# A change to a kernel

A Trainium2 kernel in raw Bass for eight cores. Each change is traced through the code before it is run; then its result is given, and at the end why.

## The inputs

From the reference program:

~~~python
D_MODEL = 1024
BATCH = 4
SEQ = 8192
DEPTH = 1
ATTN_HEADS = 8
HEAD_DIM = 64
ATTN_QK_WIDTH = ATTN_HEADS * 2 * HEAD_DIM
ATTN_V_WIDTH = ATTN_HEADS * 2 * HEAD_DIM
ATTN_WIDTH = ATTN_V_WIDTH
CONV_WIDTH = D_MODEL
CONV_K = 3
N_BRANCHES = 2
NUM_BUCKETS = 32
MAX_DISTANCE = 128
Q_BLOCK = 128
DEEPNORM_ALPHA = (2.0 * DEPTH) ** 0.25
DEEPNORM_BETA = (8.0 * DEPTH) ** -0.25
LN_EPS = 1e-5
RMS_EPS = 1e-5
NEG_INF = -1e30
IN_WIDTHS = [ATTN_QK_WIDTH, ATTN_QK_WIDTH, ATTN_V_WIDTH, ATTN_WIDTH,
             CONV_WIDTH, CONV_WIDTH, CONV_WIDTH, CONV_WIDTH]
IN_SPLITS = [int(s) for s in np.cumsum(IN_WIDTHS)[:-1]]
IN_TOTAL = int(sum(IN_WIDTHS))
kernel_name = "hybrid_diffattn_shortconv_gated_merge"
def setup_inputs(seed: int = 0) -> dict:
    key = jax.random.key(seed)
    ks = jax.random.split(key, 24)
    f32 = jnp.float32
    d = D_MODEL
    x = jax.random.normal(ks[0], (BATCH, SEQ, d), f32)
    c = jax.random.normal(ks[1], (BATCH, d), f32)
    w_ada = jax.random.normal(ks[2], (DEPTH, d, 3 * d), f32) * (d ** -0.5) * 0.1
    b_ada = jax.random.normal(ks[3], (DEPTH, 3 * d), f32) * 0.02
    col_scale = [1.0, 1.0, DEEPNORM_BETA, 1.0, 1.0, 1.0, DEEPNORM_BETA, 1.0]
    pieces = [jax.random.normal(kk, (DEPTH, d, wdt), f32) * (d ** -0.5) * sc
              for kk, wdt, sc in zip(jax.random.split(ks[4], len(IN_WIDTHS)), IN_WIDTHS, col_scale)]
    w_in = jnp.concatenate(pieces, axis=-1)
    lambda_q1 = jax.random.normal(ks[5], (DEPTH, HEAD_DIM), f32) * 0.1
    lambda_k1 = jax.random.normal(ks[6], (DEPTH, HEAD_DIM), f32) * 0.1
    lambda_q2 = jax.random.normal(ks[7], (DEPTH, HEAD_DIM), f32) * 0.1
    lambda_k2 = jax.random.normal(ks[8], (DEPTH, HEAD_DIM), f32) * 0.1
    subln_gain = 1.0 + 0.02 * jax.random.normal(ks[9], (DEPTH, 2 * HEAD_DIM), f32)
    rel_bias = jax.random.normal(ks[10], (NUM_BUCKETS, ATTN_HEADS), f32) * 0.3
    conv_w = jax.random.normal(ks[11], (DEPTH, CONV_K, CONV_WIDTH), f32) * (CONV_K ** -0.5)
    w_branch = jax.random.normal(ks[12], (DEPTH, N_BRANCHES, ATTN_WIDTH, d), f32) * (ATTN_WIDTH ** -0.5) * DEEPNORM_BETA
    w_gate = jax.random.normal(ks[13], (DEPTH, d, N_BRANCHES * d), f32) * (d ** -0.5)
    b_gate = jax.random.normal(ks[14], (DEPTH, N_BRANCHES * d), f32) * 0.1
    w_out = jax.random.normal(ks[15], (DEPTH, d, d), f32) * (d ** -0.5) * DEEPNORM_BETA
    ln_gain = 1.0 + 0.02 * jax.random.normal(ks[16], (DEPTH, d), f32)
    ln_bias = 0.02 * jax.random.normal(ks[17], (DEPTH, d), f32)
    return {"x": x, "c": c, "w_ada": w_ada, "b_ada": b_ada, "w_in": w_in,
            "lambda_q1": lambda_q1, "lambda_k1": lambda_k1, "lambda_q2": lambda_q2, "lambda_k2": lambda_k2,
            "subln_gain": subln_gain, "rel_bias": rel_bias, "conv_w": conv_w, "w_branch": w_branch,
            "w_gate": w_gate, "b_gate": b_gate, "w_out": w_out, "ln_gain": ln_gain, "ln_bias": ln_bias}
~~~

## The kernel

This version passes the check below. Parts that the changes do not touch are left out, as marked.

~~~python
import math
from contextlib import ExitStack
import numpy as np
import concourse.bass as bass
import concourse.mybir as mybir
from concourse.bass_utils import run_bass_kernel_spmd
F32 = mybir.dt.float32
BF16 = mybir.dt.bfloat16
ALU = mybir.AluOpType
AF = mybir.ActivationFunctionType
AX = mybir.AxisListType
D = 1024
S = 8192
NCORES = 8
LN_EPS = 1e-5
RMS_EPS = 1e-5
LAMBDA_INIT = 0.8 - 0.6 * math.exp(0.0)
ALPHA = 2.0 ** 0.25
NF = 512
class _Op:
    __slots__ = ("eng", "fn", "dma", "deps", "need", "sem", "val", "prev", "idx")
class Sched:
    NP = 12
    def __init__(self, nc, es):
        self.nc = nc
        self.es = es
        self.sem = {}
        self.cnt = {}
# ... lines 29 to 33 left out
        self.waited = {}
        self.ops = []
        self.n = 0
        self.fam = {}
        self.alias = {}
        self.touched = set()
    @staticmethod
    def family(k):
        return (k if isinstance(k, str) else k[0]).rstrip("0123456789")
    def add(self, eng, fn, reads=(), writes=(), dma=False):
        op = _Op()
        op.eng, op.fn, op.dma = eng, fn, dma
        op.need, op.sem, op.val, op.prev = False, None, None, 0
        op.idx = self.n
        self.n += 1
        cand = []
        wset = set(writes)
        for k in reads:
            if k in wset:
                continue
            w = self.lastw.get(k)
            if w is not None:
                cand.append(w)
        for k in wset:
            w = self.lastw.get(k)
            if w is not None:
                cand.append(w)
            cand.extend(self.readers.get(k, ()))
        for k in list(reads) + list(wset):
            if k in self.touched:
                continue
            self.touched.add(k)
            f = self.family(k)
            self.fam.setdefault(f, []).append(k)
            for g in self.alias.get(f, ()):
                for k2 in self.fam.get(g, ()):
                    w = self.lastw.get(k2)
                    if w is not None:
                        cand.append(w)
                    cand.extend(self.readers.get(k2, ()))
        latest = {}
        deps = []
        seen = set()
        for d in cand:
            if id(d) in seen:
                continue
            seen.add(id(d))
            if d.dma:
                deps.append(d)
                continue
            if d.eng == "pe" and eng == "pe" and not dma:
                continue
            cur = latest.get(d.eng)
            if cur is None or d.idx > cur.idx:
                latest[d.eng] = d
        for d in latest.values():
            d.need = True
            deps.append(d)
        op.deps = deps
        for k in wset:
            self.lastw[k] = op
            self.readers[k] = []
        for k in reads:
            if k not in wset:
                self.readers.setdefault(k, []).append(op)
        self.ops.append(op)
        return op
    def dma(self, eng, out, in_, reads=(), writes=()):
        return self.add(eng, lambda e: e.dma_start(out=out, in_=in_), reads, writes, dma=True)
    def _pool(self, q):
        if q not in self.dpool:
            self.dpool[q] = [self.es.enter_context(self.nc.semaphore(f"d_{q}_{i}")) for i in range(self.NP)]
            self.dval[q] = [0] * self.NP
            self.dcnt[q] = 0
        return self.dpool[q]
    def run(self):
        nc = self.nc
        ops, self.ops = self.ops, []
        for op in ops:
            if op.dma:
                pool = self._pool(op.eng)
                i = self.dcnt[op.eng]
                self.dcnt[op.eng] += 1
                slot = i % self.NP
                op.sem = pool[slot]
                op.prev = self.dval[op.eng][slot]
                self.dval[op.eng][slot] += 16
                op.val = self.dval[op.eng][slot]
            elif op.need:
                if op.eng not in self.sem:
                    self.sem[op.eng] = self.es.enter_context(nc.semaphore(f"s_{op.eng}"))
                    self.cnt[op.eng] = 0
                self.cnt[op.eng] += 1
                op.sem = self.sem[op.eng]
# ... lines 128 to 132 left out
        def mk(e):
            def body(eng):
                waited = sched.waited.setdefault(e, {})
                for op in by.get(e, ()):
                    w = {}
                    for d in op.deps:
                        if d.val is None:
                            continue
                        k = id(d.sem)
                        if k not in w or w[k][1] < d.val:
                            w[k] = (d.sem, d.val)
                    if op.dma and op.prev > 0:
                        k = id(op.sem)
                        if k not in w or w[k][1] < op.prev:
                            w[k] = (op.sem, op.prev)
                    for k, (sem, val) in w.items():
                        if waited.get(k, 0) < val:
                            eng.wait_ge(sem, val)
                            waited[k] = val
                    ins = op.fn(eng)
                    if op.dma:
                        ins.then_inc(op.sem, 16)
                    elif op.need:
                        ins.then_inc(op.sem, 1)
                if e in sched.dpool:
                    for slot, sem in enumerate(sched.dpool[e]):
                        v = sched.dval[e][slot]
                        k = id(sem)
                        if v > 0 and waited.get(k, 0) < v:
                            eng.wait_ge(sem, v)
                            waited[k] = v
            return body
# ... lines 165 to 170 left out
class Mem:
    def __init__(self, nc, sc):
        self.nc, self.sc = nc, sc
        self.cur = 0
        self.dead = []
    class Scope:
        def __init__(self, mem):
            self.mem = mem
        def __enter__(self):
            self.es = ExitStack()
            self.base = self.mem.cur
            self.live = []
            return self
        def __exit__(self, *a):
            self.mem.dead += self.live
            self.mem.cur = self.base
            self.es.close()
        def __call__(self, name, shape, dt=F32):
# ... lines 189 to 200 left out
            return self.es.enter_context(m.nc.sbuf_tensor(name, list(shape), dt))
    def scope(self):
        return Mem.Scope(self)
def MM(out, lhsT, rhs, start=True, stop=True):
    return lambda e: e.matmul(out, lhsT, rhs, start=start, stop=stop)
def TR(out, in_, idn):
    return lambda e: e.transpose(out, in_, idn)
def ACTV(out, in_, func, bias=None, scale=None):
    kw = {}
    if bias is not None:
        kw["bias"] = bias
    if scale is not None:
        kw["scale"] = scale
    return lambda e: e.activation(out, in_, func, **kw)
def TT(out, in0, in1, op):
    return lambda e: e.tensor_tensor(out, in0, in1, op)
def TS(out, in0, s1, s2, op0, op1=None):
    if op1 is None:
        return lambda e: e.tensor_scalar(out, in0, s1, None, op0)
    return lambda e: e.tensor_scalar(out, in0, s1, s2, op0, op1)
def STT(out, in0, scalar, in1, op0, op1):
    return lambda e: e.scalar_tensor_tensor(out, in0, scalar, in1, op0, op1)
def CP(out, in_):
    return lambda e: e.tensor_copy(out, in_)
def MSET(out, v):
    return lambda e: e.memset(out, v)
def build_nc():
    nc = bass.Bass("TRN2", target_bir_lowering=False)
    def din(name, shape, dt=F32):
        return nc.dram_tensor(name, list(shape), dt, kind="ExternalInput").ap()
# ... lines 231 to 253 left out
    out = nc.dram_tensor("out", [4096, D], F32, kind="ExternalOutput").ap()
    skind = "Internal"
    kT_scr = nc.dram_tensor("kT_scr", [8, 128, S], BF16, kind=skind).ap()
    v_scr = nc.dram_tensor("v_scr", [8, 128, 64, 130], BF16, kind=skind).ap()
    qT_scr = nc.dram_tensor("qT_scr", [8, 128, 4096], BF16, kind=skind).ap()
    uT_scr = nc.dram_tensor("uT_scr", [8, 128, 8, 512], BF16, kind=skind).ap()
    o_scr = nc.dram_tensor("o_scr", [4096, D], BF16, kind=skind).ap()
    ya_scr = nc.dram_tensor("ya_scr", [8, 128, 8, 512], BF16, kind=skind).ap()
    yc_scr = nc.dram_tensor("yc_scr", [8, 128, 8, 512], BF16, kind=skind).ap()
    fp_scr_t = nc.dram_tensor("fp_scr", [8, NF], F32, kind=skind)
    fp_scr = fp_scr_t.ap()
    with ExitStack() as es:
        sc = Sched(nc, es)
        mem = Mem(nc, sc)
        PS = [es.enter_context(nc.psum_tensor(f"ps{i}", [128, 1024], F32)) for i in range(4)]
        PSB = [p.bitcast(BF16) for p in PS]
        def bk(i, h=None):
            if h is None:
                return [("ps", i, 0), ("ps", i, 1)]
            return [("ps", i, h)]
        def pv(b, n=512):
            return PS[b[0]][:, b[1] * 512: b[1] * 512 + n]
        psrot = [4]
        def next_bank():
            i = psrot[0] % 8
            psrot[0] += 1
            return (i // 2, i % 2)
        ev = [0]
        def evac(out_ap, in_ap, reads, writes, scale=None, bias=None):
            ev[0] += 1
            if ev[0] % 2 == 0:
                if scale is None:
                    sc.add("dve", CP(out_ap, in_ap), reads=reads, writes=writes)
                elif bias is None:
                    sc.add("dve", TS(out_ap, in_ap, scale, None, ALU.mult), reads=reads, writes=writes)
                else:
                    sc.add("dve", TS(out_ap, in_ap, scale, bias, ALU.mult, ALU.add), reads=reads, writes=writes)
            else:
                if scale is None:
                    sc.add("act", ACTV(out_ap, in_ap, AF.Copy), reads=reads, writes=writes)
                elif bias is None:
                    sc.add("act", ACTV(out_ap, in_ap, AF.Copy, scale=scale), reads=reads, writes=writes)
                else:
                    sc.add("act", ACTV(out_ap, in_ap, AF.Identity, bias=bias, scale=scale), reads=reads, writes=writes)
        def bn(out_ap, in_ap, reads, writes):
            sc.add("dve", lambda e: e.bn_stats(out_ap, in_ap), reads=reads, writes=writes)
        def bna(out_ap, in_ap, reads, writes):
            sc.add("dve", lambda e: e.bn_aggr(out_ap, in_ap), reads=reads, writes=writes)
        def wsrc(w, c0, n=256):
            return w[:, c0:c0 + n].rearrange("(k p) c -> p k c", p=128)
        sp_ = es.enter_context(mem.scope())
# ... lines 305 to 311 left out
        gain08 = sp_("gain08", [128, 128])
        uTh = sp_("uTh", [128, 8, 128], BF16)
        hmask = sp_("hmask", [128, 128])
        TPb = sp_("TPb", [128, 8, 4, 64], BF16)
# ... lines 316 to 318 left out
        QORD = [0, 11, 1, 10, 2, 9, 3, 15, 4, 14, 5, 13, 6, 12, 7, 8]
        UORD = [x_ for y_ in range(8) for x_ in (15 - y_, y_)]
        with mem.scope() as sba:
# ... lines 322 to 337 left out
            with mem.scope() as sb0:
# ... lines 339 to 351 left out
                def ld_x(t):
                    s = t % 2
                    sc.dma("sp", xt[s][:], x_kv[t * 512:(t + 1) * 512, :].rearrange("(a p) d -> p a d", p=128),
                           writes=[("xt", s)])
# ... lines 356 to 359 left out
                def ld_ada(k):
                    sc.dma("sp", ringf[k % 4], w_ada[k * 128:(k + 1) * 128, 0:2048], writes=ringk[k % 4])
# ... lines 362 to 365 left out
                def pump_wa(n):
                    for _ in range(n):
                        if wq_a:
                            dst_, key_, base_, c0_ = wq_a.pop(0)
                            s_ = ctr[0] % 2
                            ctr[0] += 1
                            sc.dma("sp", stg[s_][:], wsrc(w_in, base_ + c0_), writes=[("stgA", s_)])
                            if s_ == 0:
                                sc.add("act", ACTV(dst_[:, :, c0_:c0_ + 256], stg[s_][:], AF.Copy), reads=[("stgA", s_)],
                                       writes=[(key_, c0_ // 256)])
                            else:
                                sc.add("dve", CP(dst_[:, :, c0_:c0_ + 256], stg[s_][:]), reads=[("stgA", s_)],
                                       writes=[(key_, c0_ // 256)])
# ... lines 379 to 406 left out
                sc.add("act", ACTV(fps[:], PS[2][0:8, 0:NF], AF.Exp, bias=nrb[:, 0:1]), reads=["nrb"],
                       writes=bk(2, 0) + ["fps"])
                sc.dma("act", fp_scr, fps[:], reads=["fps"], writes=["fp_scr"])
                for hf in range(2):
                    for dl in range(2):
                        sc.dma("act", TPf[64 * hf:64 * hf + 64, :, dl, :],
                               bass.AP(fp_scr_t, hf * 256 + 128 * (1 - dl), [[1, 64], [NF, 8], [1, 64]]),
                               reads=["fp_scr"], writes=[("TPf", hf, dl)])
                def ln_stats(s):
                    for a in range(4):
                        for hh in range(2):
                            bn(stats[s][:, a, hh * 6:(hh + 1) * 6], xt[s][:, a, hh * 512:(hh + 1) * 512],
                               [("xt", s)], [("stats", s, a, hh)])
                        bna(mv[s][:, a, :], stats[s][:, a, :], [("stats", s, a, 0), ("stats", s, a, 1)], [("mv", s, a)])
                    sc.add("dve", TS(rstd[s][:], mv[s][:, :, 1], LN_EPS, None, ALU.add),
                           reads=[("mv", s, a) for a in range(4)], writes=[("rstd", s)])
                    sc.add("pool", TT(rstd[s][:], rstd[s][:], mhalf[:, 0:4], ALU.pow), reads=["mhalf"],
                           writes=[("rstd", s)])
                    for a in range(4):
                        sc.add("dve", TS(xn[s][:, a, :], xt[s][:, a, :], mv[s][:, a, 0:1], rstd[s][:, a:a + 1],
                                         ALU.subtract, ALU.mult),
                               reads=[("xt", s), ("mv", s, a), ("rstd", s)], writes=[("xn", s, a)])
                ln_stats(0)
                for k in range(8):
                    for cb in range(4):
                        sc.add("pe", MM(PS[cb // 2][:, (cb % 2) * 512:(cb % 2 + 1) * 512], crep[:, k, :],
                                        ringf[k % 4][:, cb * 512:(cb + 1) * 512], start=(k == 0), stop=(k == 7)),
                               reads=ringk[k % 4] + ["crep"], writes=bk(cb // 2, cb % 2))
                    if k < 4:
                        ld_ada(k + 4)
                    if k in (0, 1):
                        pump_wa(1)
                for i in range(2):
                    sc.add("dve", TT(prod[:], PS[i][:].rearrange("p (b x) -> p b x", b=8),
                                     bass.AP(ident_f, 0, [[128, 128], [0, 8], [1, 128]]), ALU.mult),
                           reads=["ident_f"], writes=bk(i) + ["prod"])
                    sc.add("dve", (lambda o_, i_: lambda e: e.reduce_sum(o_, i_, AX.X))(modc[:, 8 * i:8 * i + 8], prod[:]),
                           reads=["prod"], writes=[("modc", i)])
                    sc.add("dve", TT(modc[:, 8 * i:8 * i + 8], modc[:, 8 * i:8 * i + 8], bac[:, 8 * i:8 * i + 8], ALU.add),
                           reads=["bac"], writes=[("modc", i)])
                sc.add("dve", TS(scale1[:], modc[:, 8:16], 1.0, None, ALU.add), reads=[("modc", 1)], writes=["scale1"])
                mk_ = [("modc", 0), "scale1"]
                pump_wa(2)
                ld_x(1)
                sc.add("dve", MSET(TPb[:, :, 0, :], 0.0), writes=["TPb0"])
                sc.add("dve", MSET(TPb[:, :, 3, :], 1.0), writes=["TPb3"])
            qsb = sba("qsb", [128, 8, 512], BF16)
            vsb = [sba(f"vsb{i}", [128, 4, 8, 130], BF16) for i in range(2)]
            def ln_uT(s):
                for dmc in range(8):
                    b = next_bank()
                    for a in range(4):
                        sc.add("pe", TR(PSB[b[0]][:, b[1] * 1024 + a * 128: b[1] * 1024 + (a + 1) * 128],
                                        xn[s][:, a, dmc * 128:(dmc + 1) * 128], ident[:]),
                               reads=[("xn", s, a), "ident"], writes=bk(*b))
                    evac(uT[s][:, dmc, :], PSB[b[0]][:, b[1] * 1024: b[1] * 1024 + 512],
                         reads=mk_, writes=bk(*b) + [("uT", s, dmc)],
                         scale=scale1[:, dmc:dmc + 1], bias=modc[:, dmc:dmc + 1])
            KT, VT, QT = [None, None], [None, None], [None, None]
            def load_piece(h, pc):
                hs = h % 2
                sc.dma("sp", QT[hs][:, pc * 1024:(pc + 1) * 1024], qT_scr[h][:, pc * 1024:(pc + 1) * 1024],
                       reads=[("qT_scr", 2 * pc), ("qT_scr", 2 * pc + 1)], writes=[("QT", hs, pc)])
                sc.dma("sp", KT[hs][:, pc * 2048:(pc + 1) * 2048], kT_scr[h][:, pc * 2048:(pc + 1) * 2048],
                       reads=[("kT_scr", t) for t in range(4 * pc, 4 * pc + 4)], writes=[("KT", hs, pc)])
                sc.dma("sp", VT[hs][:, pc * 16:(pc + 1) * 16, :], v_scr[h][:, pc * 16:(pc + 1) * 16, :],
                       reads=[("v_scr", t, a) for t in range(4 * pc, 4 * pc + 4) for a in range(4)],
                       writes=[("VT", hs, pc)])
# ... lines 475 to 551 left out
            with mem.scope() as sbh:
# ... lines 553 to 556 left out
                for hh in range(2):
                    bn(sth[:, hh * 6:(hh + 1) * 6], xh[:, hh * 512:(hh + 1) * 512], ["xh"], [("sth", hh)])
                bna(mvh[:], sth[:], [("sth", 0), ("sth", 1)], ["mvh"])
                sc.add("dve", TS(rsh[:], mvh[:, 1:2], LN_EPS, None, ALU.add), reads=["mvh"], writes=["rsh"])
                sc.add("pool", TT(rsh[:], rsh[:], mhalf[:, 0:1], ALU.pow), reads=["mhalf"], writes=["rsh"])
                a_tile(12)
                sc.add("dve", TS(xhn[:], xh[:], mvh[:, 0:1], rsh[:, 0:1], ALU.subtract, ALU.mult),
                       reads=["xh", "mvh", "rsh"], writes=["xhn"])
                a_tile(13)
                for dmc in range(8):
                    b = next_bank()
                    sc.add("pe", TR(PSB[b[0]][:, b[1] * 1024: b[1] * 1024 + 128], xhn[:, dmc * 128:(dmc + 1) * 128],
                                    ident[:]),
                           reads=["xhn", "ident"], writes=bk(*b))
                    evac(uTh[:, dmc, :], PSB[b[0]][:, b[1] * 1024: b[1] * 1024 + 128], reads=mk_,
                         writes=bk(*b) + [("uTh", dmc)], scale=scale1[:, dmc:dmc + 1], bias=modc[:, dmc:dmc + 1])
                a_tile(14)
            a_last = a_tile
        s1 = es.enter_context(mem.scope())
        wX = s1("wX", [128, 32768], BF16)
        wXv = wX[:].rearrange("p (k c) -> p k c", k=8)
        uTc = [s1(f"uTc{i}", [128, 8, 512], BF16) for i in range(2)]
        stgW = s1("stgW", [128, 8, 256])
        with mem.scope() as sbb:
            KT[0] = sbb("KT0", [128, S], BF16)
            VT[0] = sbb("VT0", [128, 64, 130], BF16)
            QT[0] = sbb("QT0", [128, 4096], BF16)
            NPB = 7
            PB = [sbb(f"PB{i}", [128, 2, 2, 256], BF16) for i in range(NPB)]
            for fam_, old_ in (("KT", ("xt",)), ("VT", ("xt", "stgA")), ("QT", ("stgA",))):
                assert sc.alias[fam_] == set(old_), (fam_, sc.alias[fam_])
            for pc in range(3):
                load_piece(0, pc)
            a_last(15)
            load_piece(0, 3)
            QT[1] = sbb("QT1", [128, 4096], BF16)
            KT[1] = sbb("KT1", [128, S], BF16)
            VT[1] = sbb("VT1", [128, 64, 130], BF16)
            NE = 4
            RL = [sbb(f"RL{i}", [128, 2, 2]) for i in range(NE)]
            NR = [sbb(f"NR{i}", [128, 2]) for i in range(NE)]
            T2 = [sbb(f"TX{i}", [128, 2, 128]) for i in range(NE)]
            XO = [sbb(f"XO{i}", [128, 2, 128]) for i in range(NE)]
            BS = [sbb(f"BS{i}", [128, 2, 6]) for i in range(NE)]
            MV = [sbb(f"MV{i}", [128, 2, 2]) for i in range(NE)]
            MQ = [sbb(f"MQ{i}", [128, 2]) for i in range(NE)]
            ON = [sbb(f"ON{i}", [128, 2, 128], BF16) for i in range(NE)]
            LAG = 2
            units = []
            post = {}
            strip = 0
            for h in range(8):
                for jj in (QORD if h == 0 else UORD):
                    for u in range(2 * jj + 2):
                        units.append((h, jj, u, strip))
                    last = len(units) - 1
                    for n_, nm in ((2, "x"), (3, "b"), (4, "o")):
                        post.setdefault(last + LAG + n_ - 1, []).append((nm, h, jj, strip))
                    strip += 1
            NU = len(units)
            def stage1(n):
                h, jj, u, st = units[n]
                s = n % 2
                hs = h % 2
                c0 = 128 if u == 2 * jj + 1 else 0
                qs = slice(jj * 256 + c0, (jj + 1) * 256)
                for a in range(2):
                    kb = 2 * u + a
                    for m in range(2):
                        rows = slice(64 * m, 64 * m + 64)
                        sc.add("pe", MM(PS[s][:, m * 512 + a * 256 + c0:m * 512 + a * 256 + 256],
                                        KT[hs][rows, kb * 128:(kb + 1) * 128], QT[hs][rows, qs]),
                               reads=[("KT", hs, kb // 16), ("QT", hs, jj // 4)], writes=bk(s, m))
            def stage2(n):
                h, jj, u, st = units[n]
                s = n % 2
                if jj == 14 and u == 4 and h + 1 < 8:
                    for pc in range(4):
                        load_piece(h + 1, pc)
                p = n % NPB
                pk = [("PB", p)]
                c0 = 128 if u == 2 * jj + 1 else 0
                src = PS[s][:].rearrange("p (m a x) -> p m a x", m=2, a=2)
                dst = PB[p][:].rearrange("p a m x -> p m a x")
                sc.add("act", ACTV(dst[:, :, :, c0:256], src[:, :, :, c0:256], AF.Exp), reads=[], writes=bk(s) + pk)
                tk = ["TPb", "TPb0", "TPb3"]
                if u == 2 * jj - 1:
                    tab = bass.AP(TPb, h * 256 + 128, [[2048, 128], [0, 2], [1, 64]])
                    o_ = PB[p][:, 1, :, 0:64]
                    sc.add("dve", TT(o_, o_, tab, ALU.mult), reads=tk, writes=pk)
                elif u >= 2 * jj:
                    w = 192 if u == 2 * jj else 128
                    tab = bass.AP(TPb, h * 256 + 64, [[2048, 128], [-64, 2], [0, 2], [1, w]])
                    o_ = PB[p][:, :, :, c0:c0 + w]
                    sc.add("dve", TT(o_, o_, tab, ALU.mult), reads=tk, writes=pk)
            def pvmm(n):
                h, jj, u, st = units[n]
                hs, p, e = h % 2, n % NPB, 2 + st % 2
                for c in range(2):
                    if c == 0 and u == 2 * jj + 1:
                        continue
                    for m in range(2):
                        for a in range(2):
                            kb = 2 * u + a
                            sc.add("pe", MM(PS[e][:, c * 512 + m * 129:c * 512 + m * 129 + 129],
                                            PB[p][:, a, m, c * 128:(c + 1) * 128], VT[hs][:, kb, 0:129],
                                            start=(kb == 0 and m == 0), stop=(m == 1 and kb == 4 * jj + 1 + 2 * c)),
                                   reads=[("PB", p), ("VT", hs, kb // 16)], writes=bk(e, c))
            def finish(nm, h, jj, st):
                e = st % NE
                pe_ = 2 + st % 2
                acc = [[PS[pe_][:, c * 512 + m * 129:c * 512 + m * 129 + 129] for m in range(2)] for c in range(2)]
                if nm == "x":
                    dens = bass.AP(PS[pe_], 128, [[1024, 128], [512, 2], [129, 2]])
                    sc.add("dve", (lambda o_, i_: lambda en: en.reciprocal(o_, i_))(RL[e][:], dens),
                           reads=[], writes=bk(pe_) + [("RL", e)])
                    sc.add("dve", TS(NR[e][:], RL[e][:, :, 1], neglam[:, 0:1], None, ALU.mult),
                           reads=[("RL", e), "neglam"], writes=[("NR", e)])
                    for c in range(2):
                        sc.add("dve", TS(T2[e][:, c, :], acc[c][1][:, 0:128], NR[e][:, c:c + 1], None, ALU.mult),
                               reads=[("NR", e)], writes=bk(pe_, c) + [("TX", e, c)])
                        sc.add("dve", STT(XO[e][:, c, :], acc[c][0][:, 0:128], RL[e][:, c, 0:1], T2[e][:, c, :],
                                          ALU.mult, ALU.add),
                               reads=[("RL", e), ("TX", e, c)], writes=bk(pe_, c) + [("XO", e, c)])
                elif nm == "b":
                    for c in range(2):
                        bn(BS[e][:, c, :], XO[e][:, c, :], [("XO", e, c)], [("BS", e, c)])
                        bna(MV[e][:, c, :], BS[e][:, c, :], [("BS", e, c)], [("MV", e, c)])
                    sc.add("dve", STT(MQ[e][:], MV[e][:, :, 0], 1.0, MV[e][:, :, 0], ALU.mult, ALU.mult),
                           reads=[("MV", e, 0), ("MV", e, 1)], writes=[("MQ", e)])
                    sc.add("dve", STT(MQ[e][:], MQ[e][:], RMS_EPS, MV[e][:, :, 1], ALU.add, ALU.add),
                           reads=[("MV", e, 0), ("MV", e, 1)], writes=[("MQ", e)])
                    sc.add("pool", TT(MQ[e][:], MQ[e][:], mhalf[:, 0:2], ALU.pow), reads=["mhalf"], writes=[("MQ", e)])
                elif nm == "o":
                    for c in range(2):
                        sc.add("dve", STT(ON[e][:, c, :], XO[e][:, c, :], MQ[e][:, c:c + 1], gain08[:], ALU.mult, ALU.mult),
                               reads=[("XO", e, c), ("MQ", e), "gain08"], writes=[("ON", e, c)])
                    sc.dma("sp", o_scr[jj * 256:(jj + 1) * 256, h * 128:(h + 1) * 128].rearrange("(c p) d -> p c d", c=2),
                           ON[e][:], reads=[("ON", e, 0), ("ON", e, 1)], writes=[("o_scr", jj // 2, h, jj % 2)])
            xq = list(range(16))
            def x_cast(i):
                sc.add("dve", CP(wXv[:, :, i * 256:(i + 1) * 256], stgW[:]), reads=["stgW"], writes=[("wX", i)])
            def x_load(i):
                sc.dma("sp", stgW[:], wsrc(w_in, 4096 + i * 256), writes=["stgW"])
            def ld_u(j):
                sc.dma("sp", uTc[j % 2][:], uT_scr[j], reads=[("uT_scr", j)], writes=[("uTc", j % 2)])
            stage1(0)
            stage1(1)
            for n in range(NU + LAG + 12):
                if n < NU:
                    stage2(n)
                if 0 <= n - LAG < NU:
                    pvmm(n - LAG)
                if n + 2 < NU:
                    stage1(n + 2)
                for f_ in post.get(n, []):
                    finish(*f_)
                if n >= 200 and (n - 200) % 100 == 0 and (n - 200) // 100 <= 16:
                    i = (n - 200) // 100
                    if i > 0:
                        x_cast(i - 1)
                    if i < 16:
                        x_load(i)
                if n in (1900, 1950):
                    ld_u((n - 1900) // 50)
        s2 = es.enter_context(mem.scope())
        wza = s2("wza", [128, 8, 1024], BF16)
        W1 = s2("Wa", [128, 8, 4, 512], BF16)
        oT = s2("oT", [128, 4, D], BF16)
        psrot[0] = 0
        def mm8(b, w3, wkey, rhs_list, rkeys, n=512):
            for k in range(8):
                sc.add("pe", MM(pv(b, n), w3(k), rhs_list[k], start=(k == 0), stop=(k == 7)),
                       reads=rkeys + [wkey], writes=bk(*b))
        def wxc(c0):
            return (lambda k: wXv[:, k, c0:c0 + 128]), ("wX", c0 // 256)
        y_blocks = [(wza[:, :, i * 256:(i + 1) * 256], ("wza", i), w_in, 3072 + i * 256) for i in range(4)]
        srcs = [(w_gate, 0), (w_gate, 1024), (w_branch[0], 0), (w_branch[1], 0)]
        for i in range(2):
            for ty in range(4):
                y_blocks.append((W1[:, :, ty, i * 256:(i + 1) * 256], ("Wa", ty, i), srcs[ty][0], srcs[ty][1] + i * 256))
        def ld_o(j):
            sc.dma("sp", oT[:], o_scr[j * 512:(j + 1) * 512, :].rearrange("(a p) c -> p a c", p=128),
                   reads=[("o_scr", j, h, o) for h in range(8) for o in range(2)], writes=["oT"])
# ... lines 741 to 750 left out
            def halo(cb):
                b1 = next_bank()
                mm8(b1, *wxc(1024 + cb * 128), hl, hk, n=128)
                b2 = next_bank()
                mm8(b2, *wxc(2048 + cb * 128), hl, hk, n=128)
                sc.add("dve", TT(vh[:, cb, :], pv(b1, 128), hmask[:], ALU.mult), reads=["hmask"],
                       writes=bk(*b1) + [("vh", cb)])
                sc.add("dve", TT(vh[:, cb, :], pv(b2, 128), vh[:, cb, :], ALU.mult), reads=[],
                       writes=bk(*b2) + [("vh", cb)])
# ... lines 760 to 838 left out
            def z_load():
                if nld[0] < len(z_blocks):
                    q = nld[0]
                    nld[0] += 1
                    sc.dma("sp", stgs[q % 3], wsrc(z_blocks[q][2], z_blocks[q][3]), writes=[stgk[q % 3]])
# ... lines 844 to 856 left out
            def ld_c(j):
                sc.dma("sp", yc[:], yc_scr[j], reads=[("yc_scr", j)], writes=["ycy"])
# ... lines 859 to 944 left out
def _bucket(n):
    if n < 16:
        return n
    v = np.log(np.float32(n) / np.float32(16.0)) / np.float32(math.log(128 / 16)) * np.float32(16.0)
    return min(16 + int(np.float32(v)), 31)
# ... lines 950 to 1011 left out
def out_rows(core):
    return np.arange(S).reshape(64, 2, 64)[:, core % 2].reshape(-1)
_NC_CACHE = {}
def kernel(**inputs):
    if "nc" not in _NC_CACHE:
        _NC_CACHE["nc"] = build_nc()
    nc = _NC_CACHE["nc"]
    maps = make_in_maps(inputs)
    res = run_bass_kernel_spmd(nc, maps, core_ids=list(range(NCORES)))
    outp = np.empty((4, S, D), np.float32)
    for core in range(NCORES):
        b, half = core // 2, core % 2
        o = np.asarray(res.results[core]["out"]).reshape(64, 64, D)
        outp[b].reshape(64, 2, 64, D)[:, half] = o
    return outp
~~~

## The check

Each version is built for the chip and then run in the instruction-level simulator with its race detector on. The run must end, and the outputs must be finite and agree with the reference within bounds. A version can fail by a data race, a semaphore race, a deadlock, NaN or inf, wrong values, a read of memory that it has not written, or a refusal by the build. The simulator fills memory that was never written with NaN and refuses most reads of bytes that still belong to an earlier tile. The race detector takes semaphore waits and drains, with what follows from them, as order. Queue order serves between TensorE's matmuls and transposes, except in the row-tile case below; on another engine it does not order a compute instruction's write after an earlier compute instruction's read, whatever the distance. It also counts as data races, when nothing orders them, two engines on one PSUM bank and 32-partition quadrant, reads included; two matmuls from different row tiles of one tiling mode into one bank and quadrant; and two Pool instructions in which different Q7 cores both read or both write the same 16 partitions, the cores being counted from each operand's start partition. A wait on an engine's compute instruction covers its earlier compute instructions. Most reads of SBUF or PSUM bytes last written under another tensor's name are refused, padding included.

## Change 1, to the kernel above

~~~diff
--- before.py
+++ after.py
@@ -265,8 +265,10 @@
     with ExitStack() as es:
         sc = Sched(nc, es)
         mem = Mem(nc, sc)
-        PS = [es.enter_context(nc.psum_tensor(f"ps{i}", [128, 1024], F32)) for i in range(4)]
-        PSB = [p.bitcast(BF16) for p in PS]
+        PSA = es.enter_context(nc.psum_tensor("ps", [128, 4096], F32))
+        PSAB = PSA.bitcast(BF16)
+        PS = [PSA[:, i * 1024:(i + 1) * 1024] for i in range(4)]
+        PSB = [PSAB[:, i * 2048:(i + 1) * 2048] for i in range(4)]
         def bk(i, h=None):
             if h is None:
                 return [("ps", i, 0), ("ps", i, 1)]
@@ -437,7 +439,7 @@
                     if k in (0, 1):
                         pump_wa(1)
                 for i in range(2):
-                    sc.add("dve", TT(prod[:], PS[i][:].rearrange("p (b x) -> p b x", b=8),
+                    sc.add("dve", TT(prod[:], PS[i].rearrange("p (b x) -> p b x", b=8),
                                      bass.AP(ident_f, 0, [[128, 128], [0, 8], [1, 128]]), ALU.mult),
                            reads=["ident_f"], writes=bk(i) + ["prod"])
                     sc.add("dve", (lambda o_, i_: lambda e: e.reduce_sum(o_, i_, AX.X))(modc[:, 8 * i:8 * i + 8], prod[:]),
@@ -581,8 +583,8 @@
             KT[0] = sbb("KT0", [128, S], BF16)
             VT[0] = sbb("VT0", [128, 64, 130], BF16)
             QT[0] = sbb("QT0", [128, 4096], BF16)
-            NPB = 7
-            PB = [sbb(f"PB{i}", [128, 2, 2, 256], BF16) for i in range(NPB)]
+            NPB = 5
+            PB = [sbb(f"PB{i}", [128, 1600], BF16) for i in range(NPB)]
             for fam_, old_ in (("KT", ("xt",)), ("VT", ("xt", "stgA")), ("QT", ("stgA",))):
                 assert sc.alias[fam_] == set(old_), (fam_, sc.alias[fam_])
             for pc in range(3):
@@ -592,95 +594,124 @@
             QT[1] = sbb("QT1", [128, 4096], BF16)
             KT[1] = sbb("KT1", [128, S], BF16)
             VT[1] = sbb("VT1", [128, 64, 130], BF16)
-            NE = 4
+            NE = 3
             RL = [sbb(f"RL{i}", [128, 2, 2]) for i in range(NE)]
             NR = [sbb(f"NR{i}", [128, 2]) for i in range(NE)]
-            T2 = [sbb(f"TX{i}", [128, 2, 128]) for i in range(NE)]
-            XO = [sbb(f"XO{i}", [128, 2, 128]) for i in range(NE)]
+            AC = [sbb(f"AC{i}", [128, 2, 258]) for i in range(NE)]
             BS = [sbb(f"BS{i}", [128, 2, 6]) for i in range(NE)]
             MV = [sbb(f"MV{i}", [128, 2, 2]) for i in range(NE)]
             MQ = [sbb(f"MQ{i}", [128, 2]) for i in range(NE)]
             ON = [sbb(f"ON{i}", [128, 2, 128], BF16) for i in range(NE)]
             LAG = 2
+            for i in range(NPB):
+                sc.add("pool", MSET(PB[i][:, 0:64], 0.0), writes=[("PB", i)])
+            POS3 = {(0, 0): 0, (1, 0): 256, (0, 1): 512, (1, 1): 768, (2, 0): 1024, (2, 1): 1280}
+            ORD3 = [(0, 0), (0, 1), (1, 0), (2, 1), (2, 0), (1, 1)]
+            POSD = {(0, 0): 0, (1, 0): 256, (3, 0): 448, (0, 1): 512, (1, 1): 768, (3, 1): 960, (2, 0): 1024, (2, 1): 1152}
+            ORDD = [(0, 0), (0, 1), (2, 0), (1, 1), (1, 0), (2, 1), (3, 0), (3, 1)]
             units = []
             post = {}
             strip = 0
             for h in range(8):
                 for jj in (QORD if h == 0 else UORD):
-                    for u in range(2 * jj + 2):
-                        units.append((h, jj, u, strip))
+                    nb = 4 * jj
+                    sizes = [3] * (nb // 3) if nb % 3 == 0 else (
+                        [3] * (nb // 3) + [2] if nb % 3 == 2 else [3] * (nb // 3 - 1) + [2, 2])
+                    k0 = 0
+                    for u, sz_ in enumerate(sizes):
+                        units.append((h, jj, u, strip, k0, sz_))
+                        k0 += sz_
+                    units.append((h, jj, len(sizes), strip, k0, 4))
                     last = len(units) - 1
-                    for n_, nm in ((2, "x"), (3, "b"), (4, "o")):
-                        post.setdefault(last + LAG + n_ - 1, []).append((nm, h, jj, strip))
+                    for n_, nm in ((0, "a"), (1, "x"), (2, "b"), (3, "o")):
+                        post.setdefault(last + LAG + n_, []).append((nm, h, jj, strip))
                     strip += 1
             NU = len(units)
+            def piece(jj, k0, nb, i, m):
+                x0 = 64 * i if nb == 4 else 0
+                return (POSD if nb == 4 else POS3)[i, m], x0, 256 - x0
             def stage1(n):
-                h, jj, u, st = units[n]
+                h, jj, u, st, k0, nb = units[n]
                 s = n % 2
                 hs = h % 2
-                c0 = 128 if u == 2 * jj + 1 else 0
-                qs = slice(jj * 256 + c0, (jj + 1) * 256)
-                for a in range(2):
-                    kb = 2 * u + a
-                    for m in range(2):
-                        rows = slice(64 * m, 64 * m + 64)
-                        sc.add("pe", MM(PS[s][:, m * 512 + a * 256 + c0:m * 512 + a * 256 + 256],
-                                        KT[hs][rows, kb * 128:(kb + 1) * 128], QT[hs][rows, qs]),
-                               reads=[("KT", hs, kb // 16), ("QT", hs, jj // 4)], writes=bk(s, m))
+                for i, m in (ORDD if nb == 4 else [o_ for o_ in ORD3 if o_[0] < nb]):
+                    kb = k0 + i
+                    pos, x0, w = piece(jj, k0, nb, i, m)
+                    rows = slice(64 * m, 64 * m + 64)
+                    bnk = 3 * s + pos // 512
+                    sc.add("pe", MM(PSA[:, 1536 * s + pos:1536 * s + pos + w],
+                                    KT[hs][rows, kb * 128:(kb + 1) * 128],
+                                    QT[hs][rows, jj * 256 + x0:(jj + 1) * 256]),
+                           reads=[("KT", hs, kb // 16), ("QT", hs, jj // 4)], writes=bk(bnk // 2, bnk % 2))
             def stage2(n):
-                h, jj, u, st = units[n]
+                h, jj, u, st, k0, nb = units[n]
                 s = n % 2
-                if jj == 14 and u == 4 and h + 1 < 8:
+                if jj == 14 and u == 3 and h + 1 < 8:
                     for pc in range(4):
                         load_piece(h + 1, pc)
                 p = n % NPB
                 pk = [("PB", p)]
-                c0 = 128 if u == 2 * jj + 1 else 0
-                src = PS[s][:].rearrange("p (m a x) -> p m a x", m=2, a=2)
-                dst = PB[p][:].rearrange("p a m x -> p m a x")
-                sc.add("act", ACTV(dst[:, :, :, c0:256], src[:, :, :, c0:256], AF.Exp), reads=[], writes=bk(s) + pk)
+                w = {2: 1024, 3: 1536, 4: 1280}[nb]
+                bw = [k_ for b_ in range(3 * s, 3 * s + (w + 511) // 512) for k_ in bk(b_ // 2, b_ % 2)]
+                sc.add("act", ACTV(PB[p][:, 64:64 + w], PSA[:, 1536 * s:1536 * s + w], AF.Exp), reads=[], writes=bw + pk)
                 tk = ["TPb", "TPb0", "TPb3"]
-                if u == 2 * jj - 1:
+                if nb < 4 and k0 + nb == 4 * jj:
+                    ps0 = 64 + POS3[nb - 1, 0]
+                    dm = POS3[nb - 1, 1] - POS3[nb - 1, 0]
                     tab = bass.AP(TPb, h * 256 + 128, [[2048, 128], [0, 2], [1, 64]])
-                    o_ = PB[p][:, 1, :, 0:64]
+                    o_ = bass.AP(PB[p], ps0, [[1600, 128], [dm, 2], [1, 64]])
                     sc.add("dve", TT(o_, o_, tab, ALU.mult), reads=tk, writes=pk)
-                elif u >= 2 * jj:
-                    w = 192 if u == 2 * jj else 128
-                    tab = bass.AP(TPb, h * 256 + 64, [[2048, 128], [-64, 2], [0, 2], [1, w]])
-                    o_ = PB[p][:, :, :, c0:c0 + w]
+                elif nb == 4:
+                    tab = bass.AP(TPb, h * 256 + 64, [[2048, 128], [0, 2], [0, 2], [1, 128]])
+                    o_ = bass.AP(PB[p], 64, [[1600, 128], [512, 2], [256, 2], [1, 128]])
+                    sc.add("dve", TT(o_, o_, tab, ALU.mult), reads=tk, writes=pk)
+                    tab = bass.AP(TPb, h * 256 + 64, [[2048, 128], [0, 2], [1, 128]])
+                    o_ = bass.AP(PB[p], 64 + 1024, [[1600, 128], [128, 2], [1, 128]])
+                    sc.add("dve", TT(o_, o_, tab, ALU.mult), reads=tk, writes=pk)
+                    tab = bass.AP(TPb, h * 256 + 64, [[2048, 128], [0, 2], [1, 64]])
+                    o_ = bass.AP(PB[p], 64 + 448, [[1600, 128], [512, 2], [1, 64]])
                     sc.add("dve", TT(o_, o_, tab, ALU.mult), reads=tk, writes=pk)
             def pvmm(n):
-                h, jj, u, st = units[n]
-                hs, p, e = h % 2, n % NPB, 2 + st % 2
+                h, jj, u, st, k0, nb = units[n]
+                hs, p = h % 2, n % NPB
                 for c in range(2):
-                    if c == 0 and u == 2 * jj + 1:
-                        continue
-                    for m in range(2):
-                        for a in range(2):
-                            kb = 2 * u + a
-                            sc.add("pe", MM(PS[e][:, c * 512 + m * 129:c * 512 + m * 129 + 129],
-                                            PB[p][:, a, m, c * 128:(c + 1) * 128], VT[hs][:, kb, 0:129],
+                    for i in range(nb):
+                        if nb == 4 and c == 0 and i > 1:
+                            continue
+                        kb = k0 + i
+                        for m in range(2):
+                            pos, x0, w = piece(jj, k0, nb, i, m)
+                            q0 = 64 + pos + c * 128 - x0
+                            if x0 == c * 128 + 64:
+                                lhs = bass.AP(PB[p], 0, [[1600, 128], [64 + pos, 2], [1, 64]])
+                            else:
+                                lhs = PB[p][:, q0:q0 + 128]
+                            sc.add("pe", MM(PS[3][:, c * 512 + m * 129:c * 512 + m * 129 + 129], lhs, VT[hs][:, kb, 0:129],
                                             start=(kb == 0 and m == 0), stop=(m == 1 and kb == 4 * jj + 1 + 2 * c)),
-                                   reads=[("PB", p), ("VT", hs, kb // 16)], writes=bk(e, c))
+                                   reads=[("PB", p), ("VT", hs, kb // 16)], writes=bk(3, c))
             def finish(nm, h, jj, st):
                 e = st % NE
-                pe_ = 2 + st % 2
-                acc = [[PS[pe_][:, c * 512 + m * 129:c * 512 + m * 129 + 129] for m in range(2)] for c in range(2)]
-                if nm == "x":
-                    dens = bass.AP(PS[pe_], 128, [[1024, 128], [512, 2], [129, 2]])
+                if nm == "a":
+                    for c in range(2):
+                        sc.add("dve", CP(AC[e][:, c, :], PS[3][:, c * 512:c * 512 + 258]), reads=[],
+                               writes=bk(3, c) + [("AC", e, c)])
+                elif nm == "x":
+                    dens = bass.AP(AC[e], 128, [[516, 128], [258, 2], [129, 2]])
                     sc.add("dve", (lambda o_, i_: lambda en: en.reciprocal(o_, i_))(RL[e][:], dens),
-                           reads=[], writes=bk(pe_) + [("RL", e)])
+                           reads=[("AC", e, 0), ("AC", e, 1)], writes=[("RL", e)])
                     sc.add("dve", TS(NR[e][:], RL[e][:, :, 1], neglam[:, 0:1], None, ALU.mult),
                            reads=[("RL", e), "neglam"], writes=[("NR", e)])
                     for c in range(2):
-                        sc.add("dve", TS(T2[e][:, c, :], acc[c][1][:, 0:128], NR[e][:, c:c + 1], None, ALU.mult),
-                               reads=[("NR", e)], writes=bk(pe_, c) + [("TX", e, c)])
-                        sc.add("dve", STT(XO[e][:, c, :], acc[c][0][:, 0:128], RL[e][:, c, 0:1], T2[e][:, c, :],
+                        sc.add("dve", TS(AC[e][:, c, 129:257], AC[e][:, c, 129:257], NR[e][:, c:c + 1], None, ALU.mult),
+                               reads=[("NR", e)], writes=[("AC", e, c)])
+                    for c in range(2):
+                        sc.add("dve", STT(AC[e][:, c, 0:128], AC[e][:, c, 0:128], RL[e][:, c, 0:1], AC[e][:, c, 129:257],
                                           ALU.mult, ALU.add),
-                               reads=[("RL", e), ("TX", e, c)], writes=bk(pe_, c) + [("XO", e, c)])
+                               reads=[("RL", e)], writes=[("AC", e, c)])
                 elif nm == "b":
                     for c in range(2):
-                        bn(BS[e][:, c, :], XO[e][:, c, :], [("XO", e, c)], [("BS", e, c)])
+                        bn(BS[e][:, c, :], AC[e][:, c, 0:128], [("AC", e, c)], [("BS", e, c)])
+                    for c in range(2):
                         bna(MV[e][:, c, :], BS[e][:, c, :], [("BS", e, c)], [("MV", e, c)])
                     sc.add("dve", STT(MQ[e][:], MV[e][:, :, 0], 1.0, MV[e][:, :, 0], ALU.mult, ALU.mult),
                            reads=[("MV", e, 0), ("MV", e, 1)], writes=[("MQ", e)])
@@ -689,8 +720,8 @@
                     sc.add("pool", TT(MQ[e][:], MQ[e][:], mhalf[:, 0:2], ALU.pow), reads=["mhalf"], writes=[("MQ", e)])
                 elif nm == "o":
                     for c in range(2):
-                        sc.add("dve", STT(ON[e][:, c, :], XO[e][:, c, :], MQ[e][:, c:c + 1], gain08[:], ALU.mult, ALU.mult),
-                               reads=[("XO", e, c), ("MQ", e), "gain08"], writes=[("ON", e, c)])
+                        sc.add("dve", STT(ON[e][:, c, :], AC[e][:, c, 0:128], MQ[e][:, c:c + 1], gain08[:], ALU.mult, ALU.mult),
+                               reads=[("AC", e, c), ("MQ", e), "gain08"], writes=[("ON", e, c)])
                     sc.dma("sp", o_scr[jj * 256:(jj + 1) * 256, h * 128:(h + 1) * 128].rearrange("(c p) d -> p c d", c=2),
                            ON[e][:], reads=[("ON", e, 0), ("ON", e, 1)], writes=[("o_scr", jj // 2, h, jj % 2)])
             xq = list(range(16))
@@ -711,14 +742,14 @@
                     stage1(n + 2)
                 for f_ in post.get(n, []):
                     finish(*f_)
-                if n >= 200 and (n - 200) % 100 == 0 and (n - 200) // 100 <= 16:
-                    i = (n - 200) // 100
+                if n >= 140 and (n - 140) % 66 == 0 and (n - 140) // 66 <= 16:
+                    i = (n - 140) // 66
                     if i > 0:
                         x_cast(i - 1)
                     if i < 16:
                         x_load(i)
-                if n in (1900, 1950):
-                    ld_u((n - 1900) // 50)
+                if n in (1270, 1303):
+                    ld_u((n - 1270) // 33)
         s2 = es.enter_context(mem.scope())
         wza = s2("wza", [128, 8, 1024], BF16)
         W1 = s2("Wa", [128, 8, 4, 512], BF16)
~~~

### Trace

1. The hunks, in order.
 - PSUM: one tensor `ps` [128, 4096] F32. `PS[i]` and `PSB[i]` become slices of it.
 - `prod`: `PS[i]` loses one `[:]`.
 - `PB`: 7 buffers of 1024 bf16 become 5 of 1600.
 - Epilogue: `NE` 4 to 3. `T2`/`XO` give way to `AC` [128, 2, 258] F32.
 - Pool memsets columns 0..63 of each `PB`. `POS3`/`ORD3`/`POSD`/`ORDD` place the score pieces.
 - Units hold 2, 3 or 4 key blocks. `post` gains stage "a".
 - `stage1` writes `PSA` at 1536*s + pos, so banks 3s..3s+2.
 - `stage2`: one flat exp, then mask multiplies through `bass.AP`.
 - `pvmm` accumulates only into `PS[3]`, banks 6 and 7, partly with a two-run stationary operand.
 - `finish` copies to `AC` first and works in SBUF.
 - The weight casts and `ld_u` move to 140+66i and 1270/1303.

2. PSUM size and views. 4096 fp32 is 16 KiB per partition, all eight banks, the same as four tensors of 4 KiB. `PS[1]` starts at column 1024, bank 2, and `bk(1, 0)` names that bank. The bf16 slice `i*2048` is the same byte offset. `PS[i].rearrange(...)` acts on an AP. The views and keys agree.

3. SBUF size. `PB` grows from 14336 to 16000 bytes, +1664. `T2` plus `XO` were 4*2048 = 8192, and `AC` is 3*2064 = 6192, -2000. The smaller epilogue buffers lose a copy each too. The total shrinks.

4. Units. For jj=0, `nb=0` gives `sizes=[]`, then one unit (k0=0, nb=4). For jj=1, 4%3==1 gives [2,2], then the diagonal at k0=4. For jj=2, 8%3==2 gives [3,3,2], then k0=8. For jj=15, twenty units of 3, then k0=60, the last block being 63. Non-diagonal counts for jj 1..15 sum to 165. Adding 16 makes 181 per head, so NU=1448. The last cast falls at 140+66*16=1196 and `ld_u` at 1270 and 1303, all inside the loop.

5. Does exp read a PSUM column that was never written? With nb=4, bank 0 of the set gets 0..255, 256..447 and 448..511. Bank 1 gets the same at 512. The third gets 1024..1151 and 1152..1279, and the width read is 1280. With nb=3, six pieces of 256 fill 1536. With nb=2, four fill 1024. No hole is left, and no piece crosses a bank.

6. Masks. `TPb` slot 0 is zero and slot 3 is one. The old block i used table column 64-64i+x. At x0=64i that is column 64, and after 128 columns it reaches slot 3. For i=0 and 1 the offsets 64+{0,256,512,768} match steps 512/256. For i=2 they are 1088 and 1216. For i=3 they are 512 and 1024. The block before the diagonal uses column 128, 64 wide, with dm 256 for nb=3 and 512 for nb=2. The multiplies are right.

7. The two-run operand of `pvmm`. For i=1, c=0, x0=64: the first run is columns 0..63, the memset zeros, and the second starts at 64+pos. For i=3, c=1, x0=192: the same. Who writes the zeros? The Pool `MSET` under key ("PB", i), and exp's write of that key draws a dependency on it. For i=1, c=1, q0 = 64+256+128-64 = 384, ending at 511, inside the piece. Step 64+pos is a free-dimension step, as a TensorE operand may have. This closes.

8. Accumulator, now single. `start` holds only for kb=0, m=0, first in each of banks 6 and 7. Both m groups share the bank with disjoint columns 0..128 and 129..257, so the second overwrites where its bits are clear. Stage "a" is posted at last+LAG, after `pvmm(last)` in that trip. The next strip's matmul writes `bk(3, c)` and takes the DVE copy as a dependency. Column 257 is written, since 2*129=258. The last post is at NU-1+2+3 = 1452, below NU+14. All row contractions here are 128 deep. No fault.

9. `AC` order. "x" reads both halves for `dens` (columns 128 and 257 of each 258), then scales 129..256 in place and combines into 0..127. Each writes key ("AC", e, c), and the reciprocal is a recorded reader, so the DVE semaphore waits follow. Column 257 is not overwritten by 129:257. This closes.

10. `stage1` and banks across sets. s=0 uses banks 0..2, s=1 banks 3..5, and accumulation 6..7. `bw` names every bank exp reads, so ScalarE and TensorE never share one unordered. Between two sets this closes.

11. Inside one set: do two row tiles meet in one bank? The operands are `KT[hs][rows, ...]` with `rows = slice(64 * m, 64 * m + 64)`. So m=0 starts at partition 0 and m=1 at partition 64, both 64 deep. The Trainium skill's page "TensorE: Matmul & The Clock Gate" says the row tile follows from where the operands start in SBUF, and that different row groups run concurrently. The old code wrote at `m * 512`, one bank per m.

12. New positions. Bank 0 of a set holds only m=0 and bank 1 only m=1. The third bank holds (2,0) at 1024 with (2,1) at 1280 in `POS3`, or at 1152 in `POSD`. That bank receives both row tiles, on all 128 output partitions, hence all four quadrants. The columns are disjoint, but the page "PSUM — Partial Sum Buffer" says two TensorE writes from different row tiles of one tiling mode into one bank and quadrant collide, and software must synchronise them.

13. Does anything order the pair? `add` contains `if d.eng == "pe" and eng == "pe" and not dma: continue`, so the shared key `bk(bnk // 2, bnk % 2)` yields no semaphore wait. In `ORD3`, (2,1) and (2,0) are adjacent. In `ORDD`, (2,0) and (2,1) have (1,1) and (1,0) between them, which add no wait on the first. Completion order of matmuls does not help: the check excepts row tiles from TensorE queue order. The finding stands.

14. First occurrence. Unit 0 is h=0, jj=0, k0=0, nb=4. `stage1(0)` writes PSA[:, 1024:1152] from rows 0..63 and PSA[:, 1152:1280] from rows 64..127, both in bank 2. Every diagonal and every three-block unit repeats it.

15. Weighing. Layout, masks, zero padding and space hold up in the printed lines. The mixed third bank is unordered on every schedule and is met at the first attention unit. The forecast is a data race reported as two row tiles writing one PSUM bank. Omitted lines such as `a_tile` and `__call__` do not alter that pair.

Verdict before the run: it fails with a data race (chance of passing: 4 in 100).

### Result

The version was refused by the build.

~~~text
AssertionError: matmul: the stationary operand (lhsT) lowers to [[1600, 128], [320, 2], [1, 64]], which must be a [K, M] pattern with exactly one free dimension (got 3 dims including the partition dim); slice or rearrange lhsT so its free dims merge (the compiler back end: "RHS AP can only have one free dimension")
  line 974, in build_nc: sc.run()
  line 166, in run: block.tensor(mk("pe"))
  line 152, in body: ins = op.fn(eng)
  line 205, in <lambda>: return lambda e: e.matmul(out, lhsT, rhs, start=start, stop=stop)
~~~

## Trying a fix

The build refuses `lhsT` [[1600, 128], [320, 2], [1, 64]]: 1600 is a `PB` row; 320 = 64 + 256 is `64 + pos` for i=1, m=0, c=0; 2 and 64 are runs and length. `bass.AP(PB[p], 0, ...)` sets it off: zeros and piece never merge into one free dimension, so step 7 erred; i=3, c=1 repeats it. This repair uses 128 contiguous columns: x0 becomes 128 * (i // 2), and `TPb` columns 0..63 zero the first 64 within the existing multiplies; the PB pad memset then goes. The message hides steps 12 to 14's race: bank three mixes partitions 0 and 64, and `add` drops PE dependencies. Three banks cannot separate six 256-column pieces by m, so the second row tile needs a wait or an explicit drain after the first; the patch waits on the first's semaphore.

~~~diff
--- before.py
+++ after.py
@@ -604,10 +604,8 @@
             ON = [sbb(f"ON{i}", [128, 2, 128], BF16) for i in range(NE)]
             LAG = 2
-            for i in range(NPB):
-                sc.add("pool", MSET(PB[i][:, 0:64], 0.0), writes=[("PB", i)])
             POS3 = {(0, 0): 0, (1, 0): 256, (0, 1): 512, (1, 1): 768, (2, 0): 1024, (2, 1): 1280}
             ORD3 = [(0, 0), (0, 1), (1, 0), (2, 1), (2, 0), (1, 1)]
-            POSD = {(0, 0): 0, (1, 0): 256, (3, 0): 448, (0, 1): 512, (1, 1): 768, (3, 1): 960, (2, 0): 1024, (2, 1): 1152}
-            ORDD = [(0, 0), (0, 1), (2, 0), (1, 1), (1, 0), (2, 1), (3, 0), (3, 1)]
+            POSD = {(0, 0): 0, (1, 0): 256, (0, 1): 512, (1, 1): 768, (2, 0): 1024, (3, 0): 1152, (2, 1): 1280, (3, 1): 1408}
+            ORDD = [(0, 0), (0, 1), (2, 0), (3, 0), (1, 0), (1, 1), (2, 1), (3, 1)]
             units = []
             post = {}
@@ -629,5 +627,5 @@
             NU = len(units)
             def piece(jj, k0, nb, i, m):
-                x0 = 64 * i if nb == 4 else 0
+                x0 = 128 * (i // 2) if nb == 4 else 0
                 return (POSD if nb == 4 else POS3)[i, m], x0, 256 - x0
             def stage1(n):
@@ -635,4 +633,5 @@
                 s = n % 2
                 hs = h % 2
+                third = None
                 for i, m in (ORDD if nb == 4 else [o_ for o_ in ORD3 if o_[0] < nb]):
                     kb = k0 + i
@@ -640,8 +639,13 @@
                     rows = slice(64 * m, 64 * m + 64)
                     bnk = 3 * s + pos // 512
-                    sc.add("pe", MM(PSA[:, 1536 * s + pos:1536 * s + pos + w],
+                    op = sc.add("pe", MM(PSA[:, 1536 * s + pos:1536 * s + pos + w],
                                     KT[hs][rows, kb * 128:(kb + 1) * 128],
                                     QT[hs][rows, jj * 256 + x0:(jj + 1) * 256]),
                            reads=[("KT", hs, kb // 16), ("QT", hs, jj // 4)], writes=bk(bnk // 2, bnk % 2))
+                    if pos >= 1024:
+                        if third is not None and third[0] != m:
+                            third[1].need = True
+                            op.deps.append(third[1])
+                        third = (m, op)
             def stage2(n):
                 h, jj, u, st, k0, nb = units[n]
@@ -652,5 +656,5 @@
                 p = n % NPB
                 pk = [("PB", p)]
-                w = {2: 1024, 3: 1536, 4: 1280}[nb]
+                w = {2: 1024, 3: 1536, 4: 1536}[nb]
                 bw = [k_ for b_ in range(3 * s, 3 * s + (w + 511) // 512) for k_ in bk(b_ // 2, b_ % 2)]
                 sc.add("act", ACTV(PB[p][:, 64:64 + w], PSA[:, 1536 * s:1536 * s + w], AF.Exp), reads=[], writes=bw + pk)
@@ -663,12 +667,9 @@
                     sc.add("dve", TT(o_, o_, tab, ALU.mult), reads=tk, writes=pk)
                 elif nb == 4:
-                    tab = bass.AP(TPb, h * 256 + 64, [[2048, 128], [0, 2], [0, 2], [1, 128]])
-                    o_ = bass.AP(PB[p], 64, [[1600, 128], [512, 2], [256, 2], [1, 128]])
+                    tab = bass.AP(TPb, h * 256 + 64, [[2048, 128], [0, 2], [-64, 2], [1, 192]])
+                    o_ = bass.AP(PB[p], 64, [[1600, 128], [512, 2], [256, 2], [1, 192]])
                     sc.add("dve", TT(o_, o_, tab, ALU.mult), reads=tk, writes=pk)
-                    tab = bass.AP(TPb, h * 256 + 64, [[2048, 128], [0, 2], [1, 128]])
-                    o_ = bass.AP(PB[p], 64 + 1024, [[1600, 128], [128, 2], [1, 128]])
-                    sc.add("dve", TT(o_, o_, tab, ALU.mult), reads=tk, writes=pk)
-                    tab = bass.AP(TPb, h * 256 + 64, [[2048, 128], [0, 2], [1, 64]])
-                    o_ = bass.AP(PB[p], 64 + 448, [[1600, 128], [512, 2], [1, 64]])
+                    tab = bass.AP(TPb, h * 256 + 64, [[2048, 128], [0, 2], [-64, 2], [1, 128]])
+                    o_ = bass.AP(PB[p], 64 + 1024, [[1600, 128], [256, 2], [128, 2], [1, 128]])
                     sc.add("dve", TT(o_, o_, tab, ALU.mult), reads=tk, writes=pk)
             def pvmm(n):
@@ -683,8 +684,5 @@
                             pos, x0, w = piece(jj, k0, nb, i, m)
                             q0 = 64 + pos + c * 128 - x0
-                            if x0 == c * 128 + 64:
-                                lhs = bass.AP(PB[p], 0, [[1600, 128], [64 + pos, 2], [1, 64]])
-                            else:
-                                lhs = PB[p][:, q0:q0 + 128]
+                            lhs = PB[p][:, q0:q0 + 128]
                             sc.add("pe", MM(PS[3][:, c * 512 + m * 129:c * 512 + m * 129 + 129], lhs, VT[hs][:, kb, 0:129],
                                             start=(kb == 0 and m == 0), stop=(m == 1 and kb == 4 * jj + 1 + 2 * c)),
~~~

Every stationary operand of `pvmm` is now one run of 128 columns. Diagonal widths 256, 256, 128 and 128 for both m total 1536, exactly three banks, and `PB` ends at 64 + 1536 = 1600. Masks start at table column 64 for even i and 0 for odd i. One wait on an earlier PE matmul orders the third bank, so it cannot deadlock by itself. The remaining risk is a fault in instructions that the refused build had not reached. Chance of passing: 84 in 100.

The patched version passed the check.

The run confirms that the patched version builds, ends and agrees with the reference in the simulator; it was not run on a chip. The patch cures the refusal. The new wait was not tested alone, so no run proves the race it answers. It gives up row-tile overlap in each mixed third bank and the 64-column trimming: the diagonal exp covers 1536 columns, not 1280. Not all "existing multiplies" remain: two wider ones replace three.

## Why change 1 failed

The build's message gives the rule: a stationary operand is a [K, M] pattern with exactly one free dimension, and it attributes the limit to the compiler back end. Before the change, `PB[p][:, a, m, c * 128:(c + 1) * 128]` kept it, because indexing `a` and `m` left a single run of 128 columns. The zero padding sat apart from its piece and broke that form.

On a chip. The build refuses this version, so no program exists and nothing reaches a chip.

The trace in hindsight. Step 7 went wrong. It described the two-run operand exactly, then closed it with "Step 64+pos is a free-dimension step, as a TensorE operand may have". It checked who wrote the zeros and that the step stayed off the partition dimension, but assumed without a rule that `lhsT` may carry two free dimensions. Step 64+pos with inner run 64 merges only if pos is 0, while pos there is 256, 448, 768 or 960.

Steps 11 to 14 named a second fault, two row tiles writing one bank with no wait. The refusal came first, so no run tested it; by the check's stated rules it stands. The patched version still mixes row tiles in the third bank, but adds a wait: the first matmul of the second row tile there waits for the last one of the first.

Step 15 repeated the error of step 7 by saying that the zero padding holds up in the printed lines. The verdict also ranked a race first although the build precedes any simulation.

To carry over. When a change forms the stationary operand of a matmul without `perf_mode=DoubleRow` anew, by hand or by slicing, write out its [step, count] pairs with real numbers and confirm that everything after the partition dimension merges into one free dimension, before looking for faults that only a run can show.
